# A change to a kernel

A Trainium2 kernel in Tile. Each change is traced through the code before it is run; then its result is given, and at the end why.

## The inputs

From the reference program:

~~~python
D_MODEL = 1024
BATCH = 1
SEQ = 256
DEPTH = 1
CONV_CH = 512
CONV_WIDTH = 31
N_HEADS = 8
N_KV_HEADS = 2
HEAD_DIM = 64
WINDOW = 128
ATTN_BLOCK = 128
N_GROUPS = 4
EXPERTS_PER_GROUP = 8
N_EXPERTS = N_GROUPS * EXPERTS_PER_GROUP
EXPERT_TOP_K = 2
D_FF_EXPERT = 512
MOE_BLOCK = 128
NORM_EPS = 1e-6
Q_DIM = N_HEADS * HEAD_DIM
KV_DIM = N_KV_HEADS * HEAD_DIM
IN_COLS = 2 * CONV_CH + Q_DIM + 2 * KV_DIM + 2 * D_MODEL
GRID_W = 64
CTX_LEN = 256
EPS = 1e-6
AXIS_ROPE_DIM = HEAD_DIM // 2
ROPE_THETA = 10000.0
Q_BLOCK = 128
HY_DIM = D_MODEL // 2
HY_ORDER = 2
HY_SHORT = 3
HY_EMB_BANDS = 16
HY_EMB_DIM = 1 + 2 * HY_EMB_BANDS
HY_FFN = 64
HY_FAST_DECAY = 0.3
HY_SLOW_DECAY = 1.5
HY_TARGET = 1e-2
Q_DIM_2 = N_HEADS * HEAD_DIM
KV_DIM_2 = N_KV_HEADS * HEAD_DIM
HY_COLS = (HY_ORDER + 1) * HY_DIM
GATE_COLS = 2 * D_MODEL
IN_COLS_2 = Q_DIM_2 + 2 * KV_DIM_2 + HY_COLS + GATE_COLS
PEER_HEADS = 8
PEER_N_KEYS = 128
PEER_N_EXPERTS = PEER_N_KEYS * PEER_N_KEYS
PEER_DK = 256
def setup_inputs(seed=0):
    out = dict(first_inputs(seed))
    for name, value in second_inputs(seed + 1).items():
        if name != "x":
            out[name + "_2"] = value
    return out
def setup_inputs(seed=0):
    import zlib
    import numpy as np
    out = dict(_drawn_inputs(seed))
    spreads = {}
    factors = {'g_mix': 2.696,
     'ln_conv_b': 3.033,
     'sinks': 3.08,
     'b_group': 4.952,
     'b_expert': 3.096,
     'norm_mix_g_2': 5.067,
     'norm_ffn_g_2': 23.96,
     'q_norm_g_2': 23.706,
     'k_norm_g_2': 27.862,
     'hy_conv_b_2': 4.854,
     'hf_b1_2': 5.451,
     'hf_b2_2': 5.047,
     'hf_b3_2': 3.728,
     'hf_freq_2': 8.0,
     'final_norm_g_2': 7.849,
     'b_dw': 3.029,
     'ln_conv_g': 4.182}
    for name, (base, spread) in spreads.items():
        noise = np.random.default_rng([zlib.crc32(name.encode()), seed]).standard_normal(out[name].shape)
        drawn = base * np.exp(spread * noise) if base else spread * noise
        out[name] = __import__('jax').numpy.asarray(drawn.astype(out[name].dtype))
    for name, factor in factors.items():
        out[name] = (out[name] * factor).astype(out[name].dtype)
    return out
~~~

## The kernel

This version passes the check below. Parts that the changes do not touch are left out, as marked.

~~~python
import math
from contextlib import ExitStack
import numpy as np
import concourse.bass as bass
import concourse.tile as tile
from concourse import mybir
F32 = mybir.dt.float32
F32R = mybir.dt.float32r
BF = mybir.dt.bfloat16
I32 = mybir.dt.int32
U32 = mybir.dt.uint32
AF = mybir.ActivationFunctionType
# ... lines 13 to 16 left out
D = 1024
# ... lines 18 to 30 left out
_RV = {"sinks": (0, 8), "rb": (8, 36), "qg": (44, 64), "kg": (108, 64)}
NRV = 172
class K:
    NF = 2
    HQ = (0, 2, 3, 3)
    FA = (3, 5, 7)
    F4 = (1, 4, 7, 10, 13)
    def __init__(self, tc, A, out, dbg=None):
        self.tc, self.nc, self.A, self.out, self.dbg = tc, tc.nc, A, out, dbg or {}
        self.n = 0
    def T(self, pool, shape, dt=F32, tag=None, bufs=None):
        self.n += 1
        nm = f"{tag or 't'}_{self.n}"
        kw = {"bufs": bufs} if bufs else {}
# ... lines 45 to 71 stand in the diff
            hi, lo = o
        else:
            hi = self.T(self.hp, shp, F32R, "hi")
            lo = self.T(self.hp, shp, F32R, "lo")
        ins = self.nc.scalar.activation(hi, w, AF.Copy)
        self.last_split = self.nc.vector.tensor_tensor(lo, w, hi.bitcast(F32), op=OP.subtract)
        if self.holds:
            h = self.holds.pop(0)
            if h:
                self.after(ins, h[0])
                self.after(self.last_split, h[1])
        return hi, lo
    def after(self, ins, prev):
        self.tc.add_manual_dep(ins.ins, prev.ins.name, mybir.DependencyInfo(
            mybir.DependencyClass.NoSync, mybir.DependencyReason.DATA), reason="issue order")
    def behind(self, ins, n=12):
        for q in reversed(self.nc.cur_bb.bb.instructions):
            if q is not ins.ins and q.engine == ins.ins.engine:
# ... lines 90 to 94 left out
    def split(self, pool, src, tag, bufs=None):
        shp = list(src.shape)
        hi = self.T(pool, shp, F32R, tag + "h", bufs)
        lo = self.T(pool, shp, F32R, tag + "l", bufs)
        self.nc.scalar.activation(hi, src, AF.Copy)
        self.nc.vector.tensor_tensor(lo, src, hi.bitcast(F32), op=OP.subtract)
        return hi, lo
# ... lines 102 to 109 left out
    def rsqrt(self, pool, src, scale, shape, eps=EPS, tag=None):
        nc = self.nc
        v = self.T(pool, shape, F32, (tag or "rsq") + "v", 2)
        y = self.T(pool, shape, F32, (tag or "rsq") + "y", 2)
        nc.vector.tensor_scalar(v, src, scale, eps, op0=OP.mult, op1=OP.add)
        m = self.mhalf
        n = 1
        for s in shape[1:]:
            n *= s
        m = m[:, :n]
        if len(shape) == 3:
            m = m.rearrange("p (a b) -> p a b", a=shape[1])
# ... lines 122 to 132 left out
        else:
            self.last_sq = nc.scalar.activation(scr, x, AF.Square, accum_out=ss)
        if c == 0:
            nc.vector.tensor_scalar(e, ss, 1.0 / D, EPS, op0=OP.mult, op1=OP.add)
        else:
            nc.vector.tensor_scalar(v, ss, 1.0 / D, e, op0=OP.mult, op1=OP.add)
            nc.gpsimd.tensor_tensor(y, v, self.mhalf[:, 0:1], op=OP.pow)
        return self.rq[4]
    def cv(self, name, i=0, n=1):
        o, w = _CV[name]
        return self.cvt[:, o + i:o + i + n]
    def build(self):
        tc, nc, A = self.tc, self.nc, self.A
# ... lines 146 to 152 stand in the diff
            er = es.enter_context(ExitStack())
            self.rpool = lambda n: er.enter_context(tc.tile_pool(name=n, bufs=1, side="right"))
            self.wi = 0
            self.pace = self.wrap = self.pe_hold = None
            self.holds = []
            def pool(st, name, bufs=1):
                return st.enter_context(tc.tile_pool(name=name, bufs=bufs, reuse_waits="tile"))
            with ExitStack() as e1:
# ... lines 161 to 168 stand in the diff
                self.cvt = self.T(l1, [128, NCV], F32, "cv")
                nc.sync.dma_start(self.cvt, A["cvec"])
                self.ident = self.T(keep, [128, 128], F32, "ident")
                nc.scalar.dma_start(self.ident, A["ident"])
                self.mhalf = self.T(keep, [128, 32], F32, "mhalf")
                nc.vector.memset(self.mhalf, -0.5)
                nc.scalar.activation(self.T(keep, [128, 1], F32, "warm"), self.mhalf[:, 0:1], AF.Tanh)
                self.iota = self.T(keep, [128, 128], F32, "iota")
                nc.scalar.dma_start(self.iota, A["iota"].to_broadcast([128, 128]))
                self.rev4 = self.T(keep, [128, 4], F32, "rev4")
                nc.vector.tensor_scalar(self.rev4, self.iota[:, 0:4], -1.0, 4.0, op0=OP.mult, op1=OP.add)
                tri = self.T(l1, [128, 128], F32, "tri")
                nc.scalar.dma_start(tri, A["tri"])
                self.trib, self.oneb = self.T(l1, [128, 128], BF, "trib"), self.T(l1, [128, 128], BF, "oneb")
                self.tri = tri
                self.rv = self.T(l1, [128, NRV], F32, "rv")
                nc.scalar.dma_start(self.rv, A["rvec"].to_broadcast([128, NRV]))
                with ExitStack() as e2:
                    self.m1 = pool(e2, "m1")
                    self.adag = self.ada()
                    self.mix1()
                    self.ada_end()
                with ExitStack() as e2:
# ... lines 192 to 200 stand in the diff
                    self.open_bp = late
                    self.moe()
                ew.close()
# ... lines 204 to 210 stand in the diff
            with ExitStack() as e1:
                self.pb = pool(e1, "pb")
                self.rt = pool(e1, "rt")
                self.gp = pool(e1, "gp", 3)
                self.peer()
    def xT(self, pool, x3, rstd, sc, bi, tag, xr=None, f=None, both=False, x32=None, early=(0,), behind=None):
        nc = self.nc
        fpool = f or pool
        xr = x3 if xr is x3 else self.T(xr or pool, [128, 2, D], F32, "xxr")
        for t in range(2):
            iv = nc.vector.tensor_scalar(xr[:, t, :], x3[:, t, :], rstd[:, t:t + 1], None, op0=OP.mult)
            if behind:
                self.after(iv, behind)
        ia = self.last_sq
        if both:
            hl = self.T(pool, [128, 8, 2, S], F32R, tag)
            hi, lo = hl[:, :, 0], hl[:, :, 1]
        else:
            hi = self.T(pool, [128, 8, S], F32R, tag + "h")
            lo = self.T(pool, [128, 8, S], F32R, tag + "l")
        pv = [self.ps().rearrange("p (a t) -> p a t", a=2) for _ in range(4)]
# ... lines 232 to 238 left out
        holds = [(ia, iv) if e else None for e in early]
        pairs = []
        for k in range(8):
            a, p = k % 2, pv[k % 4][:, k // 4, :]
            if bi:
                if a == 0:
                    f = self.T(fpool, [128, 2, S], F32, "xf", 2)
                i0, ia = ia, nc.scalar.activation(hi[:, k, :], p, AF.Identity, scale=sc(k), bias=bi(k))
# ... lines 247 to 253 left out
                if a:
                    iv = nc.vector.tensor_tensor(lo[:, k - 1:k + 1, :], f, hi[:, k - 1:k + 1, :].bitcast(F32),
                                                 op=OP.subtract)
            else:
                ia = nc.scalar.activation(hi[:, k, :], p, AF.Copy, scale=sc(k))
                iv = nc.vector.scalar_tensor_tensor(lo[:, k, :], p, sc(k), hi[:, k, :].bitcast(F32),
# ... lines 260 to 263 left out
        if x32 is not None:
# ... lines 265 to 267 left out
        return hl if both else (hi, lo)
    def col_group(self, srcs, xh, xl):
        w = [self.wsplit(self.wload(src, [8, 128])) for src in srcs]
        p = [self.ps()[:, :S] for _ in srcs]
# ... lines 272 to 275 left out
    def col_tile4(self, src, x):
        w = self.wload(src, [8, 128])
# ... lines 278 to 284 left out
    def col_tile(self, src, xh, xl, nk=8):
        w = self.wload(src, [nk, 128])
# ... lines 287 to 298 left out
    def ada_late(self):
        if self.late:
            self.ada_part(*self.late)
        self.late = None
    def ada(self):
        nc, A, keep, l1 = self.nc, self.A, self.keep, self.l1
# ... lines 305 to 313 left out
        for b in range(4):
            w = []
            for u in range(4):
                w.append(self.wload(A["ada"][4 * b + u].rearrange("p (k c) -> p k c", k=2), [2, 512]))
# ... lines 318 to 330 left out
            self.late = b, sx
# ... lines 332 to 348 left out
    def ada_vec(self, lo, hi, n, parts=(), i0=0):
        nc, m = self.nc, self.modT
        nc.vector.tensor_tensor(m[:, lo:hi, 0:n], m[:, lo:hi, 0:n],
                                self.cv("ada_b", lo, hi - lo)[:, :, None].to_broadcast([128, hi - lo, n]), op=OP.add)
# ... lines 353 to 355 left out
    def ada_row(self):
# ... lines 357 to 359 left out
        th = self.T(self.hp, [128, D], F32, "lo")
        nc.scalar.activation(th, self.scb, AF.Tanh, scale=0.5)
        nc.vector.scalar_tensor_tensor(self.scb, th, 1.0, self.scb, op0=OP.add, op1=OP.mult)
    def ada2(self):
        nc, m = self.nc, self.modT
        for s in range(32):
            w = self.wload(self.A["adat"][s], [1024])
# ... lines 367 to 382 left out
    def mix1(self):
        nc, m1, A = self.nc, self.m1, self.A
        ws = A["ws1"]
        wi = [0]
        def nxt():
            wi[0] += 1
            return ws[wi[0] - 1]
        self.ada_on, self.ada_n, self.ada_to, self.late = False, 0, 16, None
# ... lines 391 to 393 left out
        xh, xl = self.xT(m1, self.h, rstd, lambda k: self.cv("g_mix", k), None, "x", x32=x32, early=(1,))
# ... lines 395 to 417 left out
        def pace():
            for _ in range(6):
# ... lines 420 to 439 left out
        w = self.wload(nxt().rearrange("p (k c) -> p k c", k=8), [8, 128])
# ... lines 441 to 450 left out
        for j in range(16):
            src = nxt().rearrange("p (k c) -> p k c", k=8)
            p = self.col_tile4(src, x32) if j in self.F4 else self.col_tile(src, xh, xl)
# ... lines 454 to 456 left out
        for g in (cg, self.ag):
            for _ in g:
# ... lines 459 to 463 left out
        for jj in range(4):
            for _ in range(4):
                self.ada_step()
            wa = self.wsplit(self.wload(nxt(), [1024]))
            next(lg, 0)
            for a in range(2):
                self.merge_a(2 * jj + a, wa, a, attnh, attnl, th[:, 8 + 2 * jj + a, :])
                next(lg, 0)
        for _ in lg:
            pass
        for jj in range(4):
            wc = self.wsplit(self.wload(nxt(), [1024]))
            self.ada_step()
            for a in range(2):
                j = 2 * jj + a
# ... lines 479 to 505 left out
    def tokmajor_out(self, nxt, mh, ml, fin, more):
        def part(w, kk, t, p):
            wh, wl = w
            s = slice(t * 128, (t + 1) * 128)
            for a in range(2):
                k = 2 * kk + a
                self.mm3(p[t], mh[:, k, s], ml[:, k, s], wh[:, a, :], wl[:, a, :], k == 0, k == 7)
        for c in range(2):
            p = [self.ps(), self.ps()]
            ws = []
            for kk in range(4):
                ws.append(self.wsplit(self.wload(nxt().rearrange("p (k c) -> p k c", k=2), [2, 512]),
                                      more() if kk == 3 else None))
                if kk < 2:
                    for t in range(2):
                        part(ws[kk], kk, t, p)
            for t in range(2):
                for kk in (2, 3):
                    part(ws[kk], kk, t, p)
# ... lines 525 to 570 left out
    def attn1(self, qT, kT, v):
        nc, m1, A = self.nc, self.m1, self.A
# ... lines 573 to 577 left out
        for n in range(2):
            k0 = 128 * (1 - n)
            nk = S - k0
            kt = nk // 128
            sc = self.T(m1, [128, 8, S], F32, "xxr")
            for jj in range(2):
                pp = [self.ps().rearrange("p (a k) -> p a k", a=2) for _ in range(2)]
                for a in range(2):
                    j = 2 * jj + a
# ... lines 587 to 590 left out
                for s in range(2):
                    h = 4 * s + 2 * jj
# ... lines 593 to 623 left out
            for c in range(kt):
# ... lines 625 to 633 left out
            for c in range(kt):
                for s in range(2):
                    nc.tensor.matmul(po[s * 64:(s + 1) * 64, :], v[:, c, s * 64:(s + 1) * 64],
                                     pT[:, c, 4 * s:4 * s + 4, :], start=c == 0, stop=c == kt - 1)
# ... lines 638 to 642 left out
    def moe(self):
        nc, me, A = self.nc, self.me, self.A
        h = self.h
        rstd = self.rh
        wr = self.wload(A["wr"], [8, 36])
        xT = self.T(me, [128, 8, S], F32, "XT", 2)
        pl = [self.ps(), self.ps()]
        pv = [self.ps().rearrange("p (a t) -> p a t", a=2) for _ in range(4)]
# ... lines 651 to 674 left out
        def v(shape, dt=F32):
            return self.T(me, [128] + shape, dt)
# ... lines 677 to 700 left out
        w2, w1 = v([2, 2]), v([2])
# ... lines 702 to 705 left out
        tt(w2[:, :, 0], gs, pg, op=OP.mult)
        tt(w2[:, :, 1], w2[:, :, 0], w1, op=OP.mult)
# ... lines 708 to 711 left out
        tt(W, M, w2[:, :, 0:1].to_broadcast([128, 2, 32]), op=OP.mult)
        W2 = v([2, 32])
        tt(W2, M2, w2[:, :, 1:2].to_broadcast([128, 2, 32]), op=OP.mult)
# ... lines 715 to 723 left out
        nc.tensor.matmul(pr[:, 64:96], oneb, Mb[:, 0, :], start=True, stop=False)
        nc.tensor.matmul(pr[:, 64:96], oneb, Mb[:, 1, :], start=False, stop=True)
        R = v([2, 32])
        nc.vector.scalar_tensor_tensor(R, pr[:, 0:64].rearrange("p (t e) -> p t e", t=2), 1.0, M,
                                       op0=OP.add, op1=OP.mult)
        ts(R, R, -1.0, None, op0=OP.add)
        cnt, cmax, cmi = v([32]), v([1]), v([1], I32)
        nc.vector.tensor_copy(cnt, pr[:, 64:96])
        nc.vector.tensor_reduce(cmax, cnt, axis=AX.X, op=OP.max)
        nc.vector.tensor_copy(cmi, cmax)
        self.R, self.W, self.cnt, self.cmi, self.xnh, self.xnl = R, W, cnt, cmi, xh, xl
        many = nc.values_load(cmi[0:1, 0:1], min_val=0, max_val=S)
        wg = A["w_gate"].rearrange("e (p k) f -> e p k f", p=128)
# ... lines 737 to 743 stand in the diff
            bb = nc.cur_bb
            traced = len(bb.bb.instructions)
            cur = nxt = cur or group(lo)
            sws, mid, pend, y = [], None, None, None
            for e in range(lo, hi + 1):
                if e < hi:
                    if e % 4 == 0 and e > lo:
# ... lines 751 to 757 stand in the diff
                    mid = self.expert_mid(st)
                    if pend:
                        self.combine(*pend)
                        pend = None
                    if e % 2 == 0:
                        sws.append(self.selw(cur[1], e % 4))
                    if e % 4 == 2 and e + 2 < 32:
                        nxt = group(e + 2)
                    back(e, True)
                if e > lo and e % 2 == 0:
                    if pend:
                        self.combine(*pend)
                    pend = y, sws.pop(0)
            self.combine(*pend)
            q = [i for i in bb.bb.instructions[traced:] if i.engine == mybir.EngineType.PE]
            for i, j in zip(q, q[1:]):
                self.tc.add_manual_dep(j, i.name, mybir.DependencyInfo(
                    mybir.DependencyClass.NoSync, mybir.DependencyReason.DATA), reason="issue order")
            return nxt
        bg, steps, fresh = None, 0, False
        def back(e, again=False):
            nonlocal bg, steps, fresh
            if self.wrap or steps * 3 >= (e + 1) * 4 or again and fresh:
                return
            if not bg:
                self.open_bp()
                bg = self.background()
            fresh = next(bg, True)
            steps += 1
        pools = self.wpools
        self.wi = 0
        self.wpools = pools + self.early
        self.wrap = pools
        cur = experts(0, 28)
        for _ in bg:
# ... lines 793 to 802 stand in the diff
        nc.vector.tensor_tensor(self.gf2, self.gf, self.gf, op=OP.mult)
        experts(28, 32, pre, cur)
    def overflow(self, many, wg, wu, wd):
        nc, me = self.nc, self.me
        tt, ts, stt = nc.vector.tensor_tensor, nc.vector.tensor_scalar, nc.vector.scalar_tensor_tensor
        with self.tc.If(many > 64):
            cnt, iota = self.cnt, self.iota
            ov = self.T(self.hp, [128, 32, 32], F32, "hi")
            x, c0, c1, ex, oh, pr, bk = [ov[:, i, :] for i in range(7)]
            ts(x, cnt, 64.0, None, op0=OP.is_gt)
            for lim in (128.0, 192.0):
                stt(x, cnt, lim, x, op0=OP.is_gt, op1=OP.add)
            nc.vector.tensor_copy(c0, x)
# ... lines 816 to 820 left out
            for j in range(7):
# ... lines 822 to 830 left out
                ts(s8[:, 2:3], s8[:, 2:3], 1000.0, -1000.0, op0=OP.mult, op1=OP.add)
                tt(s8[:, 2:3], s8[:, 2:3], s8[:, 1:2], op=OP.subtract)
                rj, wj = [ov[:, 7 + j, 8 + 2 * i:10 + 2 * i][:, :, None] for i in range(2)]
                for t in range(2):
                    tt(pr, oh, self.R[:, t, :], op=OP.mult)
                    nc.vector.tensor_reduce(rj[:, t, :], pr, axis=AX.X, op=OP.add)
                    tt(pr, oh, self.W[:, t, :], op=OP.mult)
                    nc.vector.tensor_reduce(wj[:, t, :], pr, axis=AX.X, op=OP.add)
                ts(rj, rj, s8[:, 2:3], None, op0=OP.add)
                ei = ov[:, 7 + j, 16:17].bitcast(I32)
                nc.vector.tensor_copy(ei, s8[:, 0:1])
                e = nc.values_load(ei[0:1, 0:1], engines=[mybir.EngineType.SP], min_val=0, max_val=31)
                t = self.T(self.hp, [128, D], F32, "lo")
# ... lines 844 to 853 stand in the diff
        tt = nc.vector.tensor_tensor
        n = R4.shape[2]
        sh = [128, 2, n, 64]
        if own:
            sg, sw = [x.rearrange("p (t e s) -> p t e s", t=2, e=n) for x in own[:2]]
            XT = own[2].rearrange("p (k s) -> p k s", k=8)
        else:
            sg = self.T(me, [128, 2, 4, 64], F32R, "selg", 2)[:, :, 0:n, :]
            sw = self.T(me, [128, 2, 4, 64], F32, "selw", 2)[:, :, 0:n, :]
            XT = self.T(me, [128, 8, 256], F32, "XT", 2)[:, :, 0:64 * n]
        tt(sg, self.iota[:, None, None, 0:64].to_broadcast(sh), R4[:, :, :, None].to_broadcast(sh), op=OP.is_equal)
        tt(sw, sg.bitcast(F32), W4[:, :, :, None].to_broadcast(sh), op=OP.mult)
        for k2 in range(4):
# ... lines 867 to 874 left out
            for a in range(2):
                k = 2 * k2 + a
                self.last_act = nc.scalar.activation(XT[:, k, :], p[:, a, :], AF.Copy, scale=self.cv("g_ffn", k))
        return XT, sw
    def selw(self, sw, i, n=2):
        nc, me = self.nc, self.me
        s2 = self.T(me, [128, 2, 2, 64], F32, "sel2", 2)
        for a in range(2):
            nc.vector.tensor_copy(s2[:, :, a, :], sw[:, :, i + (1 - a if n == 2 else 0), :])
        p = self.ps().rearrange("p (o t) -> p o t", o=2)
        for o in range(2):
            for t in range(2):
                src = sw[:, t, i:i + 2, :] if o == 0 and n == 2 else s2[:, t]
                nc.tensor.transpose(p[:, o, t * 128:(t + 1) * 128], src.rearrange("p a s -> p (a s)"), self.ident)
        o = self.T(me, [128, 2, S], F32R, "selwT", 2)
        nc.vector.tensor_scalar(o, p, 0.0, None, op0=OP.not_equal)
# ... lines 891 to 907 stand in the diff
        return ex
    def expert_mid(self, ex):
        nc, me = self.nc, self.me
        p = self.ps().rearrange("p (j s) -> p j s", j=4)
        for j in range(4):
            nc.tensor.transpose(p[:, j, :], ex[:, j::4], self.ident)
        th = self.T(me, [128, 4, 64], F32, "eth")
        nc.scalar.activation(th, p[:, :, 0:64], AF.Tanh, scale=0.5)
        nc.vector.scalar_tensor_tensor(th, th, 1.0, p[:, :, 0:64], op0=OP.add, op1=OP.mult)
        m = self.T(me, [128, 4, 64], F32, "em", 2)
        nc.vector.scalar_tensor_tensor(m, th, 0.5, p[:, :, 64:128], op0=OP.mult, op1=OP.mult)
        return m
# ... lines 920 to 927 stand in the diff
        if y is None:
            y = [self.T(me, [128, 2, 512], F32R, "ey" + n) for n in "hl"]
        for s in range(2):
            r = slice(64 * (s ^ odd), 64 * (s ^ odd) + 64)
            w = sw[1][r, s:s + 1]
            nc.scalar.activation(y[0][r, s, :], p[r, :], AF.Copy, scale=w)
            nc.vector.scalar_tensor_tensor(y[1][r, s, :], p[r, :], w, y[0][r, s, :].bitcast(F32),
                                           op0=OP.mult, op1=OP.subtract)
        return y
    def combine(self, y, sw, n=2):
        nc = self.nc
        for t in range(2):
            for s in range(2):
                r = slice(0, 128) if n == 2 else slice(64 * s, 64 * s + 64)
                p = self.ps()
                for i in range(2):
                    nc.tensor.matmul(p, sw[0][r, s, t * 128:(t + 1) * 128], y[i][r, s, :], start=i == 0, stop=i == 1)
                hh = self.h[:, t, s * 512:(s + 1) * 512]
                nc.vector.tensor_tensor(hh, hh, p, op=OP.add)
    def background(self):
        nc, A, l1, hp = self.nc, self.A, self.l2, self.hp
        bp = self.bp
        tt, ts, stt = nc.vector.tensor_tensor, nc.vector.tensor_scalar, nc.vector.scalar_tensor_tensor
        kv = self.T(l1, [128, 2, 512], F32, "kv")
        self.kT2, self.v2 = kv[:, 0], kv[:, 1].rearrange("p (t c) -> p t c", t=4)
        cx, ss = [], self.T(bp, [128, 2], F32, "css")
        for t in range(2):
            c = self.T(hp, [128, D], F32, "hi")
            nc.scalar.dma_start(c, A["ctx"][t * 128:(t + 1) * 128, :])
            sq = self.T(hp, [128, D], F32, "lo")
# ... lines 958 to 966 left out
        for k2 in range(4):
            if k2 % 2 == 0:
                hc.append(self.T(hp, [128, 4, S], F32, "lo"))
# ... lines 970 to 980 left out
        for i in range(2):
            w = self.T(hp, [128, 8, 128], F32, "hi")
# ... lines 983 to 1012 left out
        for i in range(3):
# ... lines 1014 to 1018 left out
            ts(n, a, 1.0 / (2 * math.pi), 12582912.0, op0=OP.mult, op1=OP.add)
            ts(n, n, -12582912.0, None, op0=OP.add)
            stt(a, n, -6.28125, a, op0=OP.mult, op1=OP.add)
            stt(a, n, -(2 * math.pi - 6.28125), a, op0=OP.mult, op1=OP.add)
# ... lines 1023 to 1035 left out
        kfc = self.T(l1, [128, 2, 512], F32, "kfc")
        for o in range(2):
            rsk = self.T(hp, [128, 2, 512], F32, "lo")
# ... lines 1039 to 1042 left out
            w4 = self.T(hp, [64, 2, 512], F32, "hi")
            nc.scalar.dma_start(w4, A["hfw4"][:, 1024 * o:1024 * o + 1024].rearrange("p (a c) -> p a c", a=2))
            for dr in range(2):
                f = self.T(hp, [128, 2, 512], F32, "hi")
                for t in range(2):
                    p = self.ps()
                    nc.tensor.matmul(p, cur[:, t * 128:(t + 1) * 128], w4[:, dr, :], start=True, stop=True)
# ... lines 1050 to 1064 left out
            sm = self.T(hp, [128, 2, 512], F32, "lo")
            df = self.T(hp, [128, 2, 512], F32, "lo")
# ... lines 1067 to 1070 left out
            kf = [kf[i // 2][:, i % 2, :] if i < 4 else kfc[:, o] for i in range(5)]
            for i in range(5):
                src = df if i in (2, 3) else sm
                p = self.ps()
                for t in range(2):
                    nc.tensor.matmul(p, FK[:, t, i * 128:(i + 1) * 128], src[:, t, :], start=t == 0, stop=t == 1)
# ... lines 1077 to 1081 left out
    def mix2(self):
        nc, m2, A, h = self.nc, self.m2, self.A, self.h
        tt, ts, stt = nc.vector.tensor_tensor, nc.vector.tensor_scalar, nc.vector.scalar_tensor_tensor
        ws = A["ws2"]
        wi = [0]
        def nxt():
            wi[0] += 1
            return ws[wi[0] - 1]
# ... lines 1090 to 1094 left out
        for t in range(2):
            o = slice(t, t + 1)
            scr = self.T(self.hp, [128, D], F32, "lo")
# ... lines 1098 to 1107 left out
        xh, xl = self.xT(m2o, h, rs, lambda k: self.ma[:, 0, k:k + 1], lambda k: self.modT[:, k, 0:1], "x", early=(1,))
# ... lines 1109 to 1119 left out
        for u in range(4):
            wh, wl = self.wsplit(self.wload(nxt().rearrange("p (k c) -> p k c", k=2), [2, 512]))
# ... lines 1122 to 1129 left out
        for u in range(2):
            wh, wl = self.wsplit(self.wload(nxt().rearrange("p (k c) -> p k c", k=4), [4, 256]))
# ... lines 1132 to 1160 left out
        late = []
        for i in range(12):
            p = self.col_tile(nxt().rearrange("p (k c) -> p k c", k=8), xh, xl)
            if len(late) > 1 or late and i > 7:
                turn(*late.pop(0))
# ... lines 1166 to 1170 left out
            if i < 8:
                late.append((i, z))
# ... lines 1173 to 1185 left out
        for _ in ag:
# ... lines 1187 to 1189 left out
        for jj in range(4):
            wa = self.wsplit(self.wload(nxt(), [1024]))
            self.ada_step()
            for a in range(2):
                next(hg, 0)
                self.merge_a(2 * jj + a, wa, a, ah, al, th[:, 2 * jj + a, :])
        for _ in hg:
            pass
        hh, hl = self.hy
        for jj in range(4):
            wh = self.wsplit(self.wload(nxt(), [1024]))
            self.ada_step()
            for a in range(2):
                j = 2 * jj + a
                self.merge_b(j, wh, a, hh, hl, th[:, 8 + j, :], th[:, j, :], mh, ml, m2)
# ... lines 1205 to 1211 stand in the diff
            sl = slice(c * 512, (c + 1) * 512)
            o = self.T(self.m2o, [128, 512], F32, "xf", 2)
            stt(o, p, 0.5, self.g1[:, sl], op0=OP.mult, op1=OP.mult)
            self.last_x2 = tt(self.x2[:, t, sl], h[:, t, sl], o, op=OP.add)
            self.rs2 = self.rms_part(self.l1, self.x2, t, c, "rx")
        def more():
            x = self.T(self.m2o, [128, 2, 2, 512], F32R, "xxr")
            return x[:, 0], x[:, 1]
        self.tokmajor_out(nxt, mh, ml, fin, more)
    def attn2(self, qk, rope):
        nc, m2 = self.nc, self.m2
        tt, ts, stt = nc.vector.tensor_tensor, nc.vector.tensor_scalar, nc.vector.scalar_tensor_tensor
        ah = self.T(m2, [128, 4, S], F32R, "ah")
# ... lines 1225 to 1251 left out
        for _ in range(4):
            yield
        qT = self.T(m2, [128, 4, S], F32, "qT")
        for jj in range(2):
            p = self.ps().rearrange("p (a t) -> p a t", a=2)
            for a in range(2):
                for t in range(2):
                    nc.tensor.transpose(p[:, a, t * 128:(t + 1) * 128],
                                        qk[:, t, (2 * jj + a) * 128:(2 * jj + a) * 128 + 128], self.ident)
            nc.scalar.activation(qT[:, 2 * jj:2 * jj + 2, :], p, AF.Copy)
# ... lines 1262 to 1313 left out
    def hyena(self, vt, x1t, x2T, FT, IV):
        nc, m2 = self.nc, self.m2
        tt = nc.vector.tensor_tensor
        src = vt
        for o in range(2):
            kf = self.kf[o]
            Y = self.T(self.m2o, [128, 4, 512], F32, "xxr")
            for i in range(2):
                U = []
                for f in (i, 2 + i):
                    p = self.ps()
                    for t in range(2):
                        nc.tensor.matmul(p, FT[:, t, f * 128:(f + 1) * 128], src[:, t, :], start=t == 0, stop=t == 1)
# ... lines 1327 to 1338 left out
            if o == 0:
# ... lines 1340 to 1346 left out
                src = y1
# ... lines 1348 to 1360 left out
    NB = [16, 8, 8, 4, 4, 2, 2, 2] + [1] * 8
# ... lines 1362 to 1368 left out
    def peer_in(self):
        px = self.px
        self.xm = self.xT(px, self.x2, self.rs2, lambda k: self.ma[:, 2, k:k + 1], lambda k: self.modT[:, 24 + k, 0:1],
                          "xm", xr=self.m2o, f=self.m2o, both=True, early=(0, 0, 1), behind=self.last_x2)
        self.x2d = self.T(self.dp, [S, D], F32, "x2d")
        self.nc.sync.dma_start(self.x2d.rearrange("(t p) d -> p t d", p=128), self.x2)
    def peer(self):
        nc, A = self.nc, self.A
# ... lines 1377 to 1382 left out
        kt = []
        self.iotb = self.T(self.rt, [128, 640], BF, "iotb")
        nc.vector.tensor_copy(self.iotb[:, 0:128], self.iota)
        nc.vector.tensor_copy(self.iotb[:, 128:640].rearrange("p (e a) -> p e a", a=4),
                              self.iota[:, :, None].to_broadcast([128, 128, 4]))
        Sc = Bf[:, 128 * ND - 4096:].rearrange("p (m t n) -> p m t n", m=16, t=2)
        rg = self.routing([Bf[:, 128 * ND - 8192 + 2048 * t:128 * ND - 6144 + 2048 * t] for t in range(2)], Sc)
        late = None
        def score(m, q, kt):
            p = self.ps()[:, :S]
            for t in range(2):
                nc.tensor.matmul(p[:, t * 128:(t + 1) * 128], q[:, t * 128:(t + 1) * 128], kt, start=True, stop=True)
            nc.scalar.activation(Sc[:, m], p.rearrange("p (t n) -> p t n", t=2), AF.Copy)
        first = dict(enumerate(self.col_group([A["wq"][m].rearrange("p (k c) -> p k c", k=8) for m in range(self.NF)],
                                              xh, xl)))
        x32 = self.T(self.px, [128, 8, S], F32, "x32")
        for m in range(16):
            if m > 2:
                next(rg, 0)
            if m % 8 == 0:
                kt = self.wload(A["keysT"][:, m * 128:(m + 8) * 128].rearrange("p (m n) -> p m n", m=8), [8, 128])
            if m in first:
                p = first[m]
            else:
                p = self.col_tile(A["wq"][m].rearrange("p (k c) -> p k c", k=8), xh, xl)
            q = self.T(self.rt, [128, S], F32, "qp", 2)
            nc.scalar.activation(q, p, AF.Copy)
            if late:
                score(*late)
            late = (m, q, kt[:, m % 8, :])
            if m == 4:
                tt(x32, xh.bitcast(F32), xl.bitcast(F32), op=OP.add)
        score(*late)
        for _ in range(3):
# ... lines 1417 to 1425 stand in the diff
        def act(c, tau, p):
            if tau < ND:
                nc.scalar.activation(B[:, c, tau:], p[:, tau:], AF.Gelu_apprx_tanh)
            if tau:
                g = self.T(self.rt, [128, ND], F32, "qp", 2)
                nc.scalar.activation(g[:, :tau], p[:, :tau], AF.Gelu_apprx_tanh)
                tt(B[:, c, :tau], B[:, c, :tau], g[:, :tau], op=OP.mult)
        nj = self.NS * self.GJ
        def gathers(n):
            nonlocal ga
            if ga is None:
                if not self.picked:
                    return
# ... lines 1439 to 1444 left out
        for c in range(128):
            if c < self.C0:
                for _ in range(2 if c < 12 else 1):
                    next(rg, 0)
            else:
                if c == self.C0:
                    for _ in rg:
# ... lines 1452 to 1458 left out
            w = self.wload(A["ut"][c].rearrange("p (k e) -> p k e", k=8), [8, 128])
# ... lines 1460 to 1465 left out
        acc = [self.ps()[:, :S] for _ in range(8)]
        def prod(c, k, w):
            self.pace_pe = nc.tensor.matmul(acc[k][:, N0:], w[:, k * 128:(k + 1) * 128], B[:, c, :],
                                            start=c == 0, stop=c == 127)
# ... lines 1470 to 1473 left out
        for c in range(126):
            gathers(128 + c)
            w = self.wload(A["v"][c], [1024])
            for k in range(8):
                prod(c, k, w)
# ... lines 1479 to 1482 left out
        last = [(c, self.wload(A["v"][c], [1024])) for c in range(126, 128)]
        gn = self.wload(A["fnorm"].to_broadcast([128, D]), [1024])
# ... lines 1485 to 1499 left out
        for _ in ga:
            pass
        g2 = self.modT[:, 40:48, 0]
        sq = self.T(self.gp, [128, 2 * D], F32, "g")
        oT = self.T(self.gp, [128, 2 * D], F32, "g").rearrange("p (i k t) -> p i k t", i=2, k=4)
        oT = [oT[:, i] for i in range(2)]
        for k in range(8):
            o = oT[k // 4][:, k % 4]
            for w in last:
# ... lines 1509 to 1511 left out
                prod(w[0], k, w[1])
# ... lines 1513 to 1530 left out
    def expand(self, x32):
# ... lines 1532 to 1535 left out
        for s in range(self.NS):
            w = self.T(self.gp, [128, 2 * D], F32, "g")[:, 0:D].rearrange("p (k g t) -> p k g t", k=8, g=G)
            nc.gpsimd.tensor_copy(w, x32[:, :, None, s * n:(s + 1) * n].to_broadcast([128, 8, G, n]))
            for hf in range(2):
                p = self.ps()
                for kk in range(4):
                    nc.tensor.transpose(p[:, kk * 128:(kk + 1) * 128],
                                        w[:, 4 * hf + kk].rearrange("p g t -> p (g t)"), self.ident)
                nc.scalar.activation(self.gx[s][:, hf * 512:(hf + 1) * 512], p, AF.Copy)
    def picks(self, e0, e1, w):
        nc = self.nc
        n, J = self.GN, self.GJ
        t = self.T(self.gp, [128, 2 * D], F32, "g")
# ... lines 1549 to 1562 left out
    def gathered(self):
        nc, A = self.nc, self.A
# ... lines 1565 to 1567 left out
        def fetch(i):
            if i < n:
                buf[i] = self.T(self.gp, [128, 2 * D], F32, "g")
# ... lines 1571 to 1601 left out
    def routing(self, halves, Sc):
# ... lines 1603 to 1616 left out
        g = self.T(self.gp, [128, 2 * D], F32, "g")
# ... lines 1618 to 1637 left out
        for t in range(2):
# ... lines 1639 to 1645 left out
            half = halves[t].bitcast(BF).rearrange("p (h x) -> p h x", h=16)
# ... lines 1647 to 1670 left out
            st = [sum(self.NB[:i]) for i in range(9)]
            ts(fa, p, float(st[1]), None, op0=OP.is_ge)
            for i in range(2, 8):
                stt(fa, p, float(st[i]), fa, op0=OP.is_ge, op1=OP.add)
            yield
            ts(fb, p, float(st[8] - 1), 0.0, op0=OP.subtract, op1=OP.max)
            tt(bf["a"], fa, fb, op=OP.add)
            ts(fb, p, float(st[1]), float(self.NB[0] // self.NB[1]), op0=OP.is_ge, op1=OP.mult)
            for i in range(2, 9):
                stt(fb, p, float(st[i]), fb, op0=OP.is_ge, op1=OP.add)
# ... lines 1681 to 1685 left out
            ts(fb, p, float(st[8]), 0.0, op0=OP.subtract, op1=OP.max)
            tt(bf["b"], fc, fb, op=OP.subtract)
            yield
            for i, (rk, e) in enumerate((("a", "e0"), ("b", "e1"))):
                oh = half[:, 8 * i:8 * i + 8, :].rearrange("p h (j a) -> p h j a", j=16)
# ... lines 1691 to 1721 left out
    def gbuild(self, B):
# ... lines 1723 to 1728 left out
        l2 = self.T(self.rt, [128, 512], F32, "gl2")
        sh = [128, 2, 128, 4]
        def prep(i):
# ... lines 1732 to 1736 left out
            l = (l2 if i % 2 else gx[:, 1536:2048]).rearrange("p (a e) -> p a e", a=4)
# ... lines 1738 to 1759 left out
def _col(w, k):
    return w.reshape(k, 128, w.shape[1]).transpose(1, 0, 2).reshape(128, -1)
def _vec(v):
    return v.reshape(-1, 128).T
def _consts():
    t01 = np.linspace(0.0, 1.0, S, dtype=np.float32)[:, None]
    w = (np.float32(2.0 * math.pi) * np.arange(S, dtype=np.float32)[:, None] / np.float32(S)).astype(np.float32)
# ... lines 1767 to 1769 left out
    lo, hi = math.log(1e-2) / 1.5, math.log(1e-2) / 0.3
    deltas = np.abs(np.linspace(lo, hi, 512, dtype=np.float32))
# ... lines 1772 to 1786 left out
    def rows(a):
        return _f(a.reshape(-1, 128, a.shape[1]).transpose(1, 0, 2))
    return _f(z.T), rows(F), rows(FK), rows(iv), rows(dec)
def rows_k(w, k):
    return [_col(w[o:o + 128 * k], k) for o in range(0, w.shape[0], 128 * k)]
# ... lines 1792 to 1801 left out
def _prep(I):
# ... lines 1803 to 1805 left out
    tiles = []
# ... lines 1807 to 1816 left out
    for w in (wa, wc):
        for jj in range(4):
            tiles.append(_col(w[:, jj * 256:(jj + 1) * 256], 4))
    def rows(w):
        return [_col(w[kk * 256:(kk + 1) * 256, c * 512:(c + 1) * 512], 2) for c in range(2) for kk in range(4)]
# ... lines 1822 to 1824 left out
    def put(name, a):
        o, n = _CV[name]
        assert a.shape[1] == n, (name, a.shape)
        cv[:a.shape[0], o:o + n] = a
# ... lines 1829 to 1845 left out
    P["ada"] = _f(np.stack([_col(I["ada_w_2"][0][kk * 256:(kk + 1) * 256, b * 512:(b + 1) * 512], 2)
                            for b in range(4) for kk in range(4)]))
# ... lines 1848 to 1855 left out
    w2 = I["w_in_2"][0]
    P["wkv2"] = _f(np.stack([_col(w2[:, 512:640], 8), _col(w2[:, 640:768], 8)]))
# ... lines 1858 to 1870 left out
    P["keysT"] = _f(np.stack([I["peer_keys1_2"][0], I["peer_keys2_2"][0]], 1).transpose(3, 0, 1, 2).reshape(128, 2048))
# ... lines 1872 to 1878 left out
    q2 = w2[:, 0:512].reshape(D, 2, 4, 64).transpose(0, 2, 1, 3).reshape(D, 512)
    tiles = rows_k(q2, 2) + rows_k(w2[:, 512:768], 4)
    for o in range(768, 4352, 128):
        tiles.append(_col(w2[:, o:o + 128], 8))
    wa, wh = I["w_attn_out_2"][0], I["w_hy_out_2"][0]
    wa = wa.reshape(2, 4, 64, D).transpose(1, 0, 2, 3).reshape(512, D)
    for w in (wa, wh):
        for jj in range(4):
            tiles.append(_col(w[:, jj * 256:(jj + 1) * 256], 4))
# ... lines 1888 to 1897 left out
def kernel(**inputs):
# ... lines 1899 to 1902 left out
    args = {n: nc.dram_tensor(f"in_{n}_dram", list(a.shape), mybir.dt.from_np(a.dtype), kind="ExternalInput").ap()
# ... lines 1904 to 1909 left out
~~~

## The check

Each version is built for the chip and then run in the instruction-level simulator with its race detector on. The run must end, and the outputs must be finite and agree with the reference within bounds. A version can fail by a data race, a semaphore race, a deadlock, NaN or inf, wrong values, a read of memory that it has not written, or a refusal by the build. The simulator fills memory that was never written with NaN and refuses most reads of bytes that still belong to an earlier tile. Tile gives a tile its slot at its first write; tiles of one tag take their slots in the order in which the code first writes them, while other ready work may be reordered; a deadlock over slots is found when the kernel is built. The race detector takes semaphore waits and drains, with what follows from them, as order. Queue order serves between TensorE's matmuls and transposes, except in the row-tile case below; on another engine it does not order a compute instruction's write after an earlier compute instruction's read, whatever the distance. It also counts as data races, when nothing orders them, two engines on one PSUM bank and 32-partition quadrant, reads included; two matmuls from different row tiles of one tiling mode into one bank and quadrant; and two Pool instructions in which different Q7 cores both read or both write the same 16 partitions, the cores being counted from each operand's start partition. A wait on an engine's compute instruction covers its earlier compute instructions. Most reads of SBUF or PSUM bytes last written under another tensor's name are refused, padding included.

## Change 1, to the kernel above

~~~diff
--- before.py
+++ after.py
@@ -45,27 +45,40 @@
         return pool.tile(list(shape), dt, name=nm, tag=tag or nm, **kw)
     def ps(self, dt=F32):
         return self.T(self.pp, [128, 512], dt, "ps")
-    def wload(self, src, shape, eng=None):
+    def pools(self, *groups):
+        self.wpools = [g[:2] + g[3:] for g in groups for _ in range(g[2])]
+        self.wi, self.half = 0, None
+    def wnext(self):
         pools = self.wpools
-        p, tag = pools[self.wi % len(pools)]
+        e = pools[self.wi % len(pools)]
         self.wi += 1
-        if p is None:
-            v = tag[:, :math.prod(shape)]
-            if len(shape) == 2:
-                v = v.rearrange("p (a b) -> p a b", a=shape[0])
-            (eng or self.nc.sync).dma_start(v, src)
-            return v
         if self.wrap and self.wi == len(pools):
             self.wpools, self.wrap, self.wi = self.wrap, None, 0
-        t = self.T(p, [128, 1024], F32, tag)
-        n = 1
-        for s in shape:
-            n *= s
+        return e
+    def wload(self, src, shape, eng=None):
+        n = math.prod(shape)
+        if self.half is None:
+            p, tag, m = self.wnext()
+            if p is None:
+                t = tag
+            else:
+                t = self.T(p, [128, 1024 * m], F32, tag)
+            if m > 1:
+                self.half = t[:, 1024:]
+        else:
+            t, self.half = self.half, None
         v = t[:, :n]
         if len(shape) == 2:
             v = v.rearrange("p (a b) -> p a b", a=shape[0])
         (eng or self.nc.sync).dma_start(v, src)
         return v
+    def wload2(self, src, shape):
+        if self.half is None and self.wpools[self.wi % len(self.wpools)][2] > 1:
+            p, tag, m = self.wnext()
+            t = self.T(p, [128, 2048], F32, tag).rearrange("p (i a b) -> p i a b", i=2, a=shape[0])
+            self.nc.sync.dma_start(t.rearrange("p i a b -> p (i a) b"), src(0, 2))
+            return [t[:, i] for i in range(2)]
+        return [self.wload(src(i, 1), shape) for i in range(2)]
     def wsplit(self, w, o=None):
         shp = list(w.shape)
         if o:
@@ -146,7 +159,7 @@
         with ExitStack() as es:
             keep = es.enter_context(tc.tile_pool(name="keep", bufs=1))
             self.keep = keep
-            self.wA = es.enter_context(tc.tile_pool(name="wA", bufs=4))
+            self.wA = es.enter_context(tc.tile_pool(name="wA", bufs=2))
             self.hp = es.enter_context(tc.tile_pool(name="hp", bufs=3))
             self.pp = es.enter_context(tc.tile_pool(name="pp", bufs=8, space=PSUM))
             self.dp = es.enter_context(tc.tile_pool(name="dp", bufs=1, space=DRAM))
@@ -161,8 +174,7 @@
                 self.l1 = l1 = pool(e1, "l1")
                 self.l2 = pool(e1, "l2")
                 ew = ExitStack()
-                wB = pool(ew, "wB", 7)
-                self.wpools = [(self.wA, "wA")] * 4 + [(wB, "wB")] * 7
+                self.pools((self.wA, "wA", 2, 2), (pool(ew, "wB", 3), "wB", 3, 2))
                 self.h = self.T(l1, [128, 2, D], F32, "h")
                 for t in range(2):
                     nc.sync.dma_start(self.h[:, t, :], A["x"][t * 128:(t + 1) * 128, :])
@@ -192,9 +204,11 @@
                     self.me = pool(e2, "me")
                     self.wE = ExitStack()
                     r = self.wi % len(self.wpools)
-                    self.wpools = self.wpools[r:] + self.wpools[:r] + [(pool(e2, "wC", 3), "wC")] * 3
-                    self.early = [(self.l2, n) for n in ("kv", "kfc", "kfa0", "kfb0", "kfa1", "kfb1")]
-                    self.early += [(pool(self.wE, "wE", 4), "wE")] * 4 + [(self.hp, "hi")] * 3 + [(self.hp, "lo")] * 3
+                    self.wpools = self.wpools[r:] + self.wpools[:r] + [(pool(e2, "wC", 2), "wC", 2)] * 2
+                    self.half = None
+                    self.early = [(self.l2, n, 1) for n in ("kv", "kfc", "kfa0", "kfb0", "kfa1", "kfb1")]
+                    self.early += [(pool(self.wE, "wE", 2), "wE", 2)] * 2
+                    self.early += [(self.hp, "hi", 1)] * 3 + [(self.hp, "lo", 1)] * 3
                     def late():
                         self.wE.close()
                         self.bp = pool(e2, "bp")
@@ -204,7 +218,7 @@
                 with ExitStack() as e2:
                     self.m2o = pool(e2, "m2o")
                     self.m2e = ExitStack()
-                    self.wpools = [(self.wA, "wA")] * 4 + [(pool(self.m2e, "wD", 3), "wD")] * 3
+                    self.pools((self.wA, "wA", 2, 2), (pool(self.m2e, "wD", 3), "wD", 3, 1))
                     self.m2 = pool(self.m2e, "m2")
                     self.mix2()
                     self.peer_in()
@@ -737,7 +751,7 @@
         wu = A["w_up"].rearrange("e (p k) f -> e p k f", p=128)
         wd = A["w_down"].rearrange("e (p j) d -> e p j d", p=128)
         def gu(e):
-            return [lambda kq, w=w: w[e][:, 2 * kq:2 * kq + 2, :] for w in (wg, wu)]
+            return [lambda q, n, w=w: w[e][:, 2 * q:2 * (q + n), :] for w in (wg, wu)]
         def experts(lo, hi, pre=None, cur=None):
             def group(e):
                 return self.gather(R[:, :, e:e + 4], W[:, :, e:e + 4])
@@ -751,7 +765,7 @@
                         cur = nxt
                     st = self.expert_up(*gu(e), cur[0][:, :, (e % 4) * 64:(e % 4) * 64 + 64], pre if e == lo else None)
                 if e > lo:
-                    y = self.expert_down(mid, lambda j: wd[e - 1][:, j, :], (e - 1) % 2, sws[0],
+                    y = self.expert_down(mid, lambda j, n: wd[e - 1][:, j:j + n, :], (e - 1) % 2, sws[0],
                                          y if e % 2 == 0 else None)
                 if e < hi:
                     back(e)
@@ -793,10 +807,10 @@
             pass
         pools = self.wpools
         self.wi = 0
-        pre = [self.up_load(*gu(28), kq) for kq in range(4)]
-        self.wpools = pools[-3:]
+        pre = [self.up_load(*gu(28), kk) for kk in range(2)]
+        self.wpools = pools[-2:]
         self.overflow(many, wg, wu, wd)
-        self.wpools, self.wi = pools, 8
+        self.wpools, self.wi, self.half = pools, 4, None
         self.gf = self.T(self.hp, [128, D], F32, "hi")
         nc.sync.dma_start(self.gf, A["gfin"].to_broadcast([128, D]))
         self.gf2 = self.T(self.hp, [128, D], F32, "hi")
@@ -844,10 +858,10 @@
                 XT, sw = self.gather(rj, wj, [self.T(self.hp, [128, 128], F32R, "lo"), t[:, 0:128], t[:, 512:D]])
                 def part(w, a, n):
                     return w[bass.ds(e, 1), :, a:a + n, :].rearrange("a p k f -> p (a k) f")
-                st = self.expert_up(lambda kq: part(wg, 2 * kq, 2), lambda kq: part(wu, 2 * kq, 2), XT)
+                st = self.expert_up(lambda q, n: part(wg, 2 * q, 2 * n), lambda q, n: part(wu, 2 * q, 2 * n), XT)
                 m = self.expert_mid(st)
                 sw = self.selw(sw, 0, 1)
-                y = self.expert_down(m, lambda i: part(wd, i, 1).rearrange("p k f -> p (k f)"), 0, sw)
+                y = self.expert_down(m, lambda j, n: part(wd, j, n), 0, sw)
                 self.combine(y, sw, 1)
     def gather(self, R4, W4, own=None):
         nc, me = self.nc, self.me
@@ -891,17 +905,17 @@
         w = self.T(me, [128, 2], F32, "slotw", 3)
         nc.vector.tensor_reduce(w, p, axis=AX.X, op=OP.add)
         return o, w
-    def up_load(self, g, u, kq):
-        return [self.wload(f(kq), [2, 512]) for f in (g, u)]
+    def up_load(self, g, u, kk):
+        return [self.wload2(lambda i, n: f(2 * kk + i, n), [2, 512]) for f in (g, u)]
     def expert_up(self, g, u, XT, pre=None):
         nc, me = self.nc, self.me
         p = self.ps()
-        for kq in range(4):
-            w = pre[kq] if pre else self.up_load(g, u, kq)
-            for a in range(2):
-                k = 2 * kq + a
+        for kk in range(2):
+            w = pre[kk] if pre else self.up_load(g, u, kk)
+            for a in range(4):
+                k = 4 * kk + a
                 for s in range(2):
-                    nc.tensor.matmul(p[64 * s:64 * s + 64, :], XT[:, k, :], w[s][:, a, :],
+                    nc.tensor.matmul(p[64 * s:64 * s + 64, :], XT[:, k, :], w[s][a // 2][:, a % 2, :],
                                      start=k == 0, stop=k == 7)
         ex = self.T(me, [128, 512], F32, "ex", 2)
         nc.scalar.activation(ex, p, AF.Copy)
@@ -920,8 +934,9 @@
     def expert_down(self, m, d, odd, sw, y=None):
         nc, me = self.nc, self.me
         p = self.ps()
+        w2 = [self.wload2(lambda i, n: d(2 * jj + i, n), [1, 1024]) for jj in range(2)]
         for j in range(4):
-            w = self.wload(d(j), [1024])
+            w = w2[j // 2][j % 2][:, 0, :]
             for s in (odd, 1 - odd):
                 r = 64 * (s ^ odd)
                 nc.tensor.matmul(p[r:r + 64, :], m[:, j, :], w[:, 512 * s:512 * s + 512], start=j == 0, stop=j == 3)
@@ -1205,7 +1220,7 @@
         while self.ada_n < self.ada_to:
             self.ada_step()
         self.m2e.close()
-        self.wpools = [(self.wA, "wA")]
+        self.pools((self.wA, "wA", 1, 2))
         self.px = self.rpool("px")
         self.x2 = self.T(self.px, [128, 2, D], F32, "x2")
         def fin(t, c, p):
@@ -1417,9 +1432,8 @@
             next(rg)
         self.expand(x32)
         w4 = self.T(self.px, [128, 4, 1024], F32, "xm")
-        self.wpools = [(self.wA, "wA")] * 4 + [(self.hp, "hi")] * 3 + [(self.hp, "lo")] * 3
-        self.wpools += [(None, w4[:, i, :]) for i in range(4)]
-        self.wi = 0
+        self.pools((self.wA, "wA", 2, 2), (self.hp, "hi", 3, 1), (self.hp, "lo", 3, 1))
+        self.wpools += [(None, w4[:, i, :], 1) for i in range(4)]
         gb = ga = self.pace_pe = None
         tau = 0
         self.sums = []
~~~

### Trace

1. Hunks in order.
- `pools`, `wnext`, `wload`, `wload2`: ring entries become `(pool, tag, m)`; a tile is `[128, 1024*m]`; with m=2 the second half waits in `self.half`; `wload2` fills a whole `[128, 2048]` tile with one sync DMA.
- `wA`: bufs 4 to 2.
- First ring: 2 `wA` and 3 `wB` entries, all m=2.
- `moe` ring: adds 2 `wC` entries (m=2), resets `half`; `early` holds 6 `l2` singles, 2 `wE` doubles, 6 `hp` singles.
- `mix2` ring: 2 `wA` doubles, 3 `wD` singles.
- `gu` and the `wd` lambda take a count `n`.
- `pre`: two `up_load` calls; overflow ring `pools[-2:]`; then `wi = 4`.
- `overflow` lambdas take a count.
- `up_load`, `expert_up`: loop over `kk`, `a` in 0..3.
- `expert_down`: both `wload2` calls come before the matmuls.
- End of `mix2`: ring of one `wA` entry.
- `peer`: ring of 2 `wA`, 3 `hi`, 3 `lo`, 4 `w4` views.

2. `pools`: `g[:2] + g[3:]` turns `(wA, "wA", 2, 2)` into `(wA, "wA", 2)`, repeated `g[2]` times. All entries built by hand are triples too, so `p, tag, m` unpacks everywhere. For `(None, w4[:, i, :], 1)`, `t = tag` and `v = t[:, :n]` reproduce the old branch. The wrap test now also runs for these entries, but `wrap` is set only in `moe` and cleared there.

3. Space per partition. `wA` 2×8 KiB = 16, as before. `wB` 3×8 = 24 against 28. `wC` 2×8 = 16 against 12. `wE` 16, as before. During `moe`, `wB`+`wC` is 40 KiB in both versions. No phase grows.

4. Indices in `expert_up`. `wload2` calls `src(0, 2)` = `f(2kk, 2)` = `w[e][:, 4kk:4kk+4, :]`, shape [128,4,512]. The destination `p (i a) b` with i=2, a=2 has b=512, a contiguous [128,4,512]. The matmul at `k = 4kk + a` reads `w[s][a // 2][:, a % 2, :]`, row `2(a//2) + a%2 = a` of the tile, source row 4kk+a = k. kk=0 gives k 0..3, kk=1 gives 4..7; `start=k == 0`, `stop=k == 7` and the matmul order are unchanged. In the fallback, `src(i, 1)` = rows 4kk+2i..4kk+2i+2 into a [2,512] view, which is the same mapping. The lambda in the comprehension is called inside `wload2` before `f` advances.

5. Indices in `expert_down`. `d(2jj, 2)` is `wd[e-1][:, 2jj:2jj+2, :]`, [128,2,1024], into i=2, a=1, b=1024. `w2[j // 2][j % 2][:, 0, :]` is row j. The fallback loads [128,1,1024] into `p (a b) -> p a b` with a=1. `jj` and `e` are read at call time. In `overflow`, `part(wg, 2q, 2n)` with q=2kk, n=2 gives rows 4kk..4kk+4, and `part(wd, j, n)` gives [128,n,1024]; the rows per partition are adjacent in DRAM. Shapes agree on both paths.

6. Can a half-written tile be read beyond its written half? Each view is `t[:, :n]` of exactly the half that its own DMA writes, under that tile's name. A dropped `half` (resets at `moe`, `mix2`, `peer`) leaves bytes unwritten and unread. A stale `half` from a closed pool? `ew.close()` is followed by `self.pools`, and `m2e.close()` likewise; both set `half = None`.

7. The `moe` ring. `pools` has 7 doubles, `early` 14 entries, 21 in all. `wr` takes the first half of a double at the ring position `wi % 7`, so `half` is set; `self.wi = 0` follows without a reset.
- Expert 0, kk=0, gate: fallback, second half of the `wr` tile, then first half of entry 0.
- kk=0 up: rest of entry 0, first half of entry 1. kk=1 gate and up: through the first half of entry 3.
- Expert 1 up: through the first half of entry 6 after three pairs... counted: rest of 3 + first of 4, rest of 4 + first of 5, rest of 5 + first of 6, then rest of 6 + entry 7 (`kv`). `half` is now None.
- Down 0: entries 8 to 11, singles. Expert 2 kk=0 gate: entry 12 (`kfb1`) and first half of entry 13 (`wE`); up: rest of 13, first of 14; kk=1 gate: rest of 14, entry 15; up: 16, 17.
- Down 1: entries 18, 19, then 20, at which `wi == 21` wraps; the last load takes the first half of `pools[0]`.
From here `half` stays set, since each `wload2` uses two halves: the fallback path runs through expert 27. `back` returns while `self.wrap` is set, so `wE.close()` comes after both `wE` tiles are fully loaded. `background` prints only direct `hp` loads.

8. Does the `wr` tile deadlock with entry 0 of the same tag? The `wr` tile is held until expert 0's kk=0 matmuls. At most its tag's bufs matter: if it is `wA` (bufs 2), the rotated ring's `wi % 7` can differ from r, yet the live set at k=0..3 is the `wr` tile, entries 0 and 1. Three `wA` tiles would need the `wr` tile and entries 0, 1 all `wA`. The matmuls k=0,1 read the `wr` tile (s=0) and entry 0's second half (s=1); entry 1 is first read at a=2. So the `wr` tile is released first, and even that case builds.

9. `pre`. `wi = 0` with `half` set from down 27. Gate kk=0: leftover half + first of entry 0; then through the first half of entry 3. Held across `overflow`: the leftover tile and entries 0..3. Which tile is the leftover? After the wrap, loads: one half, then experts 3..27 up (25×8) and downs 2..27 (26×4) = 305 halves; half 305 opens tile 153, index 152 mod 7 = 5, a `wC` entry. So one `wC` slot is held from outside the `If` until expert 28, after the `If`.

10. `overflow`, ring `pools[-2:]`, tag `wC`, one free slot, and `half` = second half of entry 3's tile.
- j=0, gate kk=0: rest of entry 3's tile, first half of new `wC` tile A (rows 2,3).
- up kk=0: second half of A (rows 0,1), first half of new tile B (rows 2,3).
B needs a slot. A is released after all its readers, including `w[0][1]` at a=2,3. In code order: a=2 s=0 reads A, a=2 s=1 reads B, a=3 s=0 reads A. Could the a=3, s=0 matmul be moved ahead? The two s chains write different partitions of `p`, and the issue-order edges are added only in `experts`, so reordering of ready work might free A before B. This needs checking further.

11. Following on: chain s=0 runs k=0..3 from entry 3's half and A; chain s=1 runs k=0,1 from A. A is then free and B loads. B also holds gate kk=1 rows 4,5; tile C holds gate rows 6,7 and up rows 4,5. B's readers (s=1 k=2,3; s=0 k=4,5) need no C. This works only if the s=0 matmul at a=3 may pass the s=1 matmul at a=2, both writing tile `p`, one bank. Whether those writes are chained depends on dependence granularity. `expert_down` has a single dependency per j: tiles hold (up 6,7 | d0), (d1 | d2), each released in order.

12. Check of the count in step 9. The loop in `experts(0, 28)` runs e to 28, with down at e−1 = 0..27: downs 2..27 are 26. Ups 3..27 are 25. 1+200+104 = 305 stands. Tile 153 has index 152; 152 = 21×7+5. Entry 5 is the first `wC`. The parity rests on `moe` having one `wload` (`wr`) before the experts; lines 651 to 674 are left out.

13. Steady loop in `experts`, with forced PE order: kk needs three tiles live from a ring of 7 with bufs matching the entries, so slots suffice. After `wi = 4`, entry 4 follows, then entry 5 (`wC`). The single-entry ring of `wA` at the end of `mix2` has 2 slots, four halves, as before.

14. Weighing. Indices, shapes and space hold. The risk is step 10: `pools[-2:]` presumes both `wC` slots free, yet the leftover half pins one across the `If`. With one slot, B's load awaits A's release, A's last reader follows B's first reader on the same PSUM tile and bank, and the pinned tile is released only after the `If`. A slot deadlock at build is the likeliest outcome; a pass needs the reordering of step 11.

Verdict before the run: it deadlocks (chance of passing: 35 in 100).

### Result

The version deadlocked.

~~~text
DeadlockException: Deadlock detected!
Tile wB_1160_6159 (needed by I-6160, InstDMACopy from kernel.py::79) is waiting for a slot of tag 'wB' of pool 'wB' (bufs=3); all of that tag's slots are held by wB_942_4885, wB_943_4888, wB_944_4891.
Tile wA_1157_6146 (needed by I-6147, InstDMACopy from kernel.py::79) is waiting for a slot of tag 'wA' of pool 'wA' (bufs=2); all of that tag's slots are held by wA_1154_6132, wA_941_4882.
Tile wC_953_4990 (needed by I-4893, BassTileConditionalBlock from kernel.py::822) is waiting for a slot of tag 'wC' of pool 'wC' (bufs=2); only 1 of that tag's slots is held (by wC_936_4851), but this control-flow block can't start until as many are free as its body uses.
If the tiles on a line above must be live at the same time, raise bufs= for their tag or give some of them another tag.
  line 1920, in kernel: with tile.TileContext(nc, schedule_with_timeline_sim=True) as tc:
~~~

## Trying a fix

Step 9 holds: wC_936 is the leftover tile, so the block at wC_953 finds one of two slots. Dropping that half before `pre` frees it. In `peer`, the second `kt` likely lands in a second half and deadlocks similarly; it must open a tile.

~~~diff
--- before.py
+++ after.py
@@ -808,4 +808,5 @@
         pools = self.wpools
         self.wi = 0
+        self.half = None
         pre = [self.up_load(*gu(28), kk) for kk in range(2)]
         self.wpools = pools[-2:]
@@ -1416,4 +1417,5 @@
                 next(rg, 0)
             if m % 8 == 0:
+                self.half = None
                 kt = self.wload(A["keysT"][:, m * 128:(m + 8) * 128].rearrange("p (m n) -> p m n", m=8), [8, 128])
             if m in first:
~~~

`pre` then fills entries 0 to 3 whole, and `overflow` alternates two free `wC` slots. In `peer`, each `kt` shares its tile with the next `wq` load, so `score` for m=7 can free the old `kt` before m=9 opens a tile. No space is added. New risks are the whole-tile path, now taken inside the `If`, and loads in left-out lines that keep a double `wA` tile alive in `mix2`. A pass is more likely than not. Chance of passing: 77 in 100.

The patched version passed the check.

The pass confirms that a `wC` slot pinned across the `If` stopped the build; the patched version was not run on a chip. The reset before `pre` cures that for the check and gives up half a tile. The `keysT` reset was not tested alone, and its parity guesses at left-out lines. Experts 0 to 27 still fill each double tile by two DMAs, because the half left by `wr` is still set at the `self.wi = 0` before `experts(0, 28)`. By the count of step 7, a reset there would let them take whole tiles and leave no half before `pre`.

## Why change 1 failed

The rule comes from the message, read for tiles that the body itself first writes: a control-flow block starts only when as many slots of a tag are free as its body uses. `overflow` needs both `wC` slots. Before the change each load had its own tile, and the eight `pre` loads took entries 0..7 of 14, none of them `wC`, so nothing read after the `If` held one.

On a chip. The build stops while the instructions are being ordered, so no program exists and nothing reaches a chip.

The trace in hindsight. The root was right, the last link wrong. Step 9 decided it, and step 12's recount of 305 halves agrees.

Step 11, "This works only if the s=0 matmul at a=3 may pass", and step 14, "a pass needs the reordering of step 11", are wrong in taking that reordering as a way to a pass. The block could not start with one slot free, whatever the matmul order. This makes the granularity doubt of steps 10 and 11 moot.

Step 13's "2 slots, four halves, as before" holds for bytes but not for slots: before, each load's slot was freed alone, and now a slot is freed only when both of its halves have been read. The `keysT` reset in the patch is aimed at this.

Step 12's parity and step 7's remark on `background` rested on left-out lines; the results are consistent with both.

To carry over. When one pool tile serves two loads through carried state such as `self.half`, check that state at every point where the ring index is reset. Before a `tc.If`, count the slots of each tag used in its body that are held by tiles still to be read after the block.
